# Hybrid sequence-mixing layer and squared-ReLU MLP with normalised residuals

A Trainium2 kernel in Tile, and a series of changes to it. Each change is traced through the code, then its result is given.

The kernel streams weight units of 1024 columns per partition through three `raw` slots, and `split` turns each but the first four, which are split in line, into a high and a low part, so that `mm3` forms an fp32 product from three TensorE matmuls. The input projections, the branch recurrences and the gates fill `merged`; the output projection, the row norm and the residual then give `h1`, whose scaled rows `u2` are transposed into `u2h` and `u2l`. The MLP takes the hidden columns in 16 pairs of 256, applies the squared ReLU in `up_out`, and sums seven formed products per group in `down_group` for all groups but the last, which the tail adds row block by row block. `prep` runs ahead of `unit()`, so the order in which `_layout` stacks units must equal the order of the `unit()` calls. Tracked accesses and slot releases order the engines, and `K` keeps marked instructions in program order.

## The inputs

The reference program's inputs, by name, type and shape:

~~~text
x: float32 [1, 512, 1024]
norm_mix_pre: float32 [1, 1024]
norm_mix_post: float32 [1, 1024]
norm_mlp_pre: float32 [1, 1024]
norm_mlp_post: float32 [1, 1024]
w_in: float32 [1, 1024, 6656]
lru_conv_w: float32 [1, 4, 256]
lru_conv_b: float32 [1, 256]
lru_w_a: float32 [1, 8, 32, 32]
lru_b_a: float32 [1, 256]
lru_w_x: float32 [1, 8, 32, 32]
lru_b_x: float32 [1, 256]
lru_lambda: float32 [1, 256]
pool_w: float32 [1, 4, 64, 64]
pool_scale: float32 [1, 256]
hgrn_lower_bound: float32 [1, 256]
hgrn_norm: float32 [1, 64]
sconv_w: float32 [1, 3, 256]
w_branch: float32 [1, 4, 256, 1024]
w_out: float32 [1, 1024, 1024]
w_up: float32 [1, 1024, 4096]
w_down: float32 [1, 4096, 1024]
~~~

## The kernel

This version passes the check below. Parts that the changes do not touch are left out, as marked.

~~~python
import math
from contextlib import ExitStack
import concourse.bass as bass
import concourse.tile as tile
from concourse import mybir
from concourse._compat import with_exitstack
F32 = mybir.dt.float32
F32R = mybir.dt.float32r
I32 = mybir.dt.int32
U8 = mybir.dt.uint8
AF = mybir.ActivationFunctionType
ALU = mybir.AluOpType
P = 128
T = 512
D = 1024
NK = D // P
NT = T // P
F = 4096
W = 256
EPS = 1e-6
CONV = 4
SCONV = 3
LRU_C = 8.0
WINS = (2, 4, 8, 16)
PAD = 16
TP = T + PAD
SLOT = {n: i for i, n in enumerate(
    ["a_x", "a_gate", "p_x", "c_q", "c_f", "c_i", "c_g", "s_b", "s_c", "s_x"])}
SLOT_ORDER = ["s_c", "s_x", "s_b", "p_x", "c_f", "c_q", "c_i", "c_g", "a_x", "a_gate"]
GATE_ORDER = [3, 1, 0, 2]
LEVELS = (1, 2, 4, 8, 16, 32, 64)
MASKED = (1, 2, 4, 8, 16)
GF = 4
NG = F // (GF * P)
PAR = {}
# ... lines 36 to 40 left out
NPAR = _o
@with_exitstack
def tile_hybrid_trunk(ctx: ExitStack, tc: tile.TileContext, x0, xT, xn, wts, dn, par, bd, cst, msk, gains, out):
    nc = tc.nc
    act, dve, pool, pe = nc.scalar, nc.vector, nc.gpsimd, nc.tensor
    cp = ctx.enter_context(tc.tile_pool(name="cp", bufs=1))
    up = ctx.enter_context(tc.tile_pool(name="up", bufs=4))
    sp = ctx.enter_context(tc.tile_pool(name="sp", bufs=3))
    rp = ctx.enter_context(tc.tile_pool(name="rp", bufs=3))
    wp = ctx.enter_context(tc.tile_pool(name="wp", bufs=6))
    npool = ctx.enter_context(tc.tile_pool(name="np", bufs=2))
    dp = ctx.enter_context(tc.tile_pool(name="dp", bufs=1, space=bass.MemoryType.DRAM))
    mix = ctx.enter_context(ExitStack())
    yp = mix.enter_context(tc.tile_pool(name="yp", bufs=8))
    ap_ = mix.enter_context(tc.tile_pool(name="ap", bufs=4))
    tp = mix.enter_context(tc.tile_pool(name="tp", bufs=10))
    cx_ = mix.enter_context(tc.tile_pool(name="cx", bufs=1))
    mixps = ctx.enter_context(ExitStack())
    mp = mixps.enter_context(tc.tile_pool(name="mp", bufs=4, space=bass.MemoryType.PSUM))
    qp = mixps.enter_context(tc.tile_pool(name="qp", bufs=4, space=bass.MemoryType.PSUM))
    K = tc.keep_in_program_order
    cnt = [0]
    def nm(s):
        cnt[0] += 1
        return f"{s}_{cnt[0]}"
    def t_tile(dt=F32):
        return tp.tile([P, 2 * TP], dt, tag="t", name=nm("t"))
    def t_full(dt=F32):
        return t_tile(dt)[:, : 2 * T].rearrange("p (c t) -> p c t", c=2)
    def t_pad():
        return t_tile().rearrange("p (c t) -> p c t", c=2)
    def s_tile(n=T):
        return sp.tile([P, T], F32, tag="s", name=nm("s"))[:, :n]
    def mm_bank():
        return mp.tile([P, T], F32, tag="mm", name=nm("mm"))
    def sm_bank():
        return qp.tile([P, T], F32, tag="sm", name=nm("sm"))
    def y_pair():
        r = []
        for s in ("hi", "lo"):
            r.append(yp.tile([P, 2 * T], F32R, tag="y", name=nm("y" + s)))
        return r
    par_s = cp.tile([P, 96], F32, name="par_s")
    ident = cp.tile([P, P], F32, name="ident")
    ones = cp.tile([P, P], F32R, name="ones")
    bd_h = cx_.tile([P, 6, P], F32R, name="bd_h")
    bd_l = cx_.tile([P, 6, P], F32R, name="bd_l")
    msk_s = cx_.tile([P, len(MASKED), 64], U8, name="msk_s")
    rstd_bc = cx_.tile([P, T], F32, name="rstd_bc")
    sbd = cx_.tile([P, 3, 2, P], F32, name="sbd")
    rst4 = cp.tile([P, NT], F32, name="rst4")
    mv4 = cp.tile([P, NT], F32, name="mv4")
    cp.tile([P, 40], F32, name="pad")
    def prm(n, i=0, w=1):
        o, _ = PAR[n]
        return par_s[:, o + i : o + i + w]
    x0t = cx_.tile([P, T + NK], F32, name="x0t")
    xt = [ap_.tile([P, 2, T], F32, tag="acc", name=nm("xt")) for _ in range(4)]
# ... lines 99 to 103 left out
    ORDER = (1, 7, 5, 6, 4, 2, 3)
    FORM = {1: 0, 2: 1, 4: 2, 7: 3, 5: 4, 6: 5, 3: 6}
    NMIX = 68
    items = [("u", i) for i in range(NMIX)]
    def more_units(n):
        m = sum(1 for x_ in items if x_[0] == "u")
        items.extend(("u", m + i) for i in range(n))
    more_units(6)
    for g in range(NG - 1):
        items.extend(("f", g, n) for n in range(7))
        if g < NG - 2:
            more_units(4)
    items[-2:-2] = [("u", None)] * 2
    more_units(GF)
    for n_, i_ in enumerate(j_ for j_, x_ in enumerate(items) if x_[0] == "u"):
        items[i_] = ("u", n_)
    NI = len(items)
    NU = wts.shape[0]
    SPARE = (66, 67)
    NFIRST = 4
    LATE = (5, 6, 7, 8, 9, 10, 72, 73)
    def xload(k):
        if k == 0:
            nc.sync.dma_start(x0t, x0)
        else:
            nc.sync.dma_start(xt[k // 2][:, k % 2], xT[k - 1])
    def load(n):
        while Wt.n_load < min(n, NU):
            i = Wt.n_load
            r = rp.tile([P, D], F32, tag="raw", name=nm("raw"))
            if i >= NFIRST:
                nc.sync.dma_start(r, wts[i])
            Wt.raw[i] = r
            Wt.n_load += 1
    def split(hi, lo, src, pin=False):
        a_ = act.activation(hi, src, AF.Copy)
        d_ = dve.tensor_tensor(lo, src, hi.bitcast(F32), ALU.subtract)
        if pin:
            K(a_)
            K(d_)
    def prep(n):
        while Wt.n_prep < min(n, NI):
            item = Wt.n_prep
            if items[item][0] == "f":
                Wt.hl[item] = form(*items[item][1:])
                Wt.n_prep += 1
                continue
            i = items[item][1]
            load(i + 1)
            r = Wt.raw.pop(i)
            if i in SPARE:
                hi, lo = (ap_.tile([P, D], F32R, tag="acc", name=nm("sp")) for _ in range(2))
            else:
                hi = wp.tile([P, D], F32R, tag="whi", name=nm("whi"))
                lo = wp.tile([P, D], F32R, tag="wlo", name=nm("wlo"))
            split(hi, lo, r, i in LATE)
            Wt.hl[item] = (hi, lo)
            Wt.n_prep += 1
            load(i + 3)
    ab = {}
    def load_ab(g, x):
        if g < NG - 1:
            r = fp_.tile([P, 2, D], F32, tag="ab", name=nm("ab"))
            nc.sync.dma_start(r, dn[g, x])
            ab[g, x] = r
    def form(g, n):
        p = ORDER[n]
        a, b = ab[g, 0], ab[g, 1]
        if n == 0:
            load_ab(g + 1, 0)
            x = xp.tile([P, 2, T], F32, tag="x", name=nm("x"))
            dve.tensor_tensor(x, a[:, :, T:], b[:, :, T:], ALU.add)
            ab[g, 7] = x
        if n == 1:
            x = xp.tile([P, 2, T], F32, tag="x", name=nm("x"))
# ... lines 179 to 184 left out
        if p == 4:
            dve.tensor_tensor(ab[g, 4], ab[g, 4], b[:, :, :T], ALU.add)
        src = {1: a[:, :, :T], 2: b[:, :, :T], 3: b[:, :, T:]}.get(p)
        if src is None:
            src = ab[g, p]
        hi = wp.tile([P, D], F32R, tag="whi", name=nm("fhi"))
        lo = wp.tile([P, D], F32R, tag="wlo", name=nm("flo"))
        split(hi.rearrange("p (j t) -> p j t", j=2), lo.rearrange("p (j t) -> p j t", j=2), src)
        return hi, lo
    use = [0]
    ahead = [4]
    WARM = 7
    def unit():
        i = use[0]
        use[0] += 1
        prep(i + ahead[0])
        return Wt.hl.pop(i)
    def mm3(ps, lh, ll, rh, rl, first, last):
        pe.matmul(ps, lh, rh, start=first, stop=False)
        pe.matmul(ps, lh, rl, start=False, stop=False)
        pe.matmul(ps, ll, rh, start=False, stop=last)
    def newton(y, v, shape_n):
        i1 = npool.tile([P, 32], I32, tag="ni", name=nm("ni"))[:, :shape_n]
        h = npool.tile([P, 32], F32, tag="nh", name=nm("nh"))[:, :shape_n]
        t = npool.tile([P, 32], F32, tag="nt", name=nm("nt"))[:, :shape_n]
        dve.tensor_scalar(i1, v.bitcast(I32), 1, None, ALU.logical_shift_right)
        dve.tensor_scalar(y.bitcast(I32), i1, -1, 0x5F3759DF, ALU.mult, ALU.add)
        dve.tensor_scalar(h, v, -0.5, None, ALU.mult)
        for _ in range(3):
            dve.tensor_tensor(t, y, y, ALU.mult)
            dve.tensor_tensor(t, t, h, ALU.mult)
            dve.scalar_tensor_tensor(y, t, 1.5, y, ALU.add, ALU.mult)
    uh = [up.tile([P, 4, T], F32R, tag="u", name=nm("uh")) for _ in range(2)]
    ul = [up.tile([P, 4, T], F32R, tag="u", name=nm("ul")) for _ in range(2)]
    def U(lst, k, a=0, b=T):
        return lst[k // 4][:, k % 4, a:b]
    def xhi(k):
        src = x0t[:, :T] if k == 0 else xt[k // 2][:, k % 2]
        g = x0t[:, T + k : T + k + 1]
        if k == 0:
            dve.tensor_scalar(U(uh, k), src, g, None, ALU.mult)
        else:
            act.activation(U(uh, k), src, AF.Copy, scale=g)
    def xlo(k):
        src = x0t[:, :T] if k == 0 else xt[k // 2][:, k % 2]
        g = x0t[:, T + k : T + k + 1]
        dve.scalar_tensor_tensor(U(ul, k), src, g, U(uh, k).bitcast(F32), ALU.mult, ALU.subtract)
    dve.memset(ones.bitcast(F32), 1.0)
    wrm = cp.tile([P, 1], F32, name="wrm")
    act.activation(wrm, ones[:, :1].bitcast(F32), AF.Sigmoid)
    load(2)
    def wload(q, i, o, e):
        q.dma_start(Wt.raw[i][:, o:e], wts[i, :, o:e])
    wload(nc.scalar, 0, 0, W)
    nc.scalar.dma_start(par_s[:, :NPAR], par)
# ... lines 240 to 249 left out
    for i in range(WARM):
        pe.matmul(wb[:, :P], ones.bitcast(F32), ones.bitcast(F32), start=True, stop=True)
    xload(4)
    load(3)
    wload(nc.sync, 2, 0, D)
    load(4)
    wload(nc.sync, 3, 0, D)
    for k in range(5, NK):
        xload(k)
    fw = [(wp.tile([P, D], F32R, tag="whi", name=nm("whi")), wp.tile([P, D], F32R, tag="wlo", name=nm("wlo")))
          for _ in range(NFIRST)]
    fr = [Wt.raw.pop(i) for i in range(NFIRST)]
    fb = [[mm_bank(), mm_bank()] for _ in range(2)]
    CUTS = {0: (0, W), 1: (W, 2 * W), 2: (2 * W, D), 4: (0, 2 * W), 6: (2 * W, D)}
    for k in range(NK):
        pair = (0, 1) if k < 4 else (2, 3)
        if k in CUTS:
            o, e = CUTS[k]
# ... lines 268 to 272 left out
        if k in CUTS:
            for i in pair:
                dve.tensor_tensor(fw[i][1][:, o:e], fr[i][:, o:e], fw[i][0][:, o:e].bitcast(F32), ALU.subtract)
        for wi, us_, first, last in ((0, uh, True, False), (0, ul, False, False), (1, uh, False, True)):
            for s_ in range(2):
                for c in range(2):
                    o_ = (k % 4) * W + c * P
                    pe.matmul(fb[s_][c], fw[pair[s_]][wi][:, o_ : o_ + P], U(us_, k),
                              start=first and k == 0, stop=last and k == NK - 1)
    b0, b1 = fb
    Wt.n_prep = use[0] = NFIRST
    xns = []
    def load_x(t):
        if t == 0:
            nc.sync.dma_start(ident, cst[0])
        xs = t_tile()[:, :D]
        nc.sync.dma_start(xs, xn[t])
        xns.append(xs)
    def load_consts():
        bd_s = t_tile()[:, : 6 * P].rearrange("p (j m) -> p j m", m=P)
        nc.sync.dma_start(bd_s, bd)
        split(bd_h, bd_l, bd_s)
        msk_f = s_tile(len(MASKED) * 64).rearrange("p (m t) -> p m t", t=64)
        nc.sync.dma_start(msk_f, msk)
        pool.tensor_copy(msk_s, msk_f)
        pool.memset(sbd, 0.0)
# ... lines 299 to 302 left out
    ssq = cx_.tile([P, NT], F32, name="ssq")
# ... lines 304 to 317 left out
    def bc_rstd(dg):
        ps = sm_bank()
        K(pe.matmul(ps, ones, dg[:, 0], start=True, stop=False))
        K(pe.matmul(ps, ones, dg[:, 1], start=False, stop=True))
        K(dve.tensor_copy(rstd_bc, ps))
    def slot_mm(bank=mm_bank, mid=None):
        bs = [bank(), bank()]
        for h in range(2):
            if h == 1 and mid:
                mid()
            wh, wl = unit()
            for kk in range(4):
                k = 4 * h + kk
                for c in range(2):
                    o = kk * W + c * P
                    mm3(bs[c], wh[:, o : o + P], wl[:, o : o + P], U(uh, k), U(ul, k), k == 0, k == NK - 1)
        return bs
    def evac(dst, ps):
        return dve.tensor_tensor(dst, ps, rstd_bc, ALU.mult)
    def emit_y(y):
        hi, lo = y_pair()
        split(hi, lo, y.rearrange("p c t -> p (c t)"))
        return (hi.rearrange("p (c t) -> p c t", c=2), lo.rearrange("p (c t) -> p c t", c=2))
# ... lines 341 to 344 left out
    def first_evacs():
        for c in range(2):
            dve.memset(cx[:, c, :PAD], 0.0)
        bc_rstd(dg)
        for c in range(2):
            K(evac(cx[:, c, PAD:], b0[c]))
        for c in range(2):
            K(evac(sx[:, c], b1[c]))
# ... lines 353 to 390 left out
    lbt = cx_.tile([P, 8], F32, name="lbt")
# ... lines 392 to 424 left out
    vz = cx_.tile([P, NT, 2, 192], F32, name="vz")
# ... lines 426 to 458 left out
    sTt = [yp.tile([P, 2 * T], F32, tag="y", name=nm("sT")) for _ in range(2)]
# ... lines 460 to 463 left out
    def lru_steps():
# ... lines 465 to 492 left out
        spt = cx_.tile([P, 16], F32, name="spt")
# ... lines 494 to 503 left out
        NS = 10
# ... lines 505 to 541 left out
    def hgrn_steps():
        def scores(B):
            bk = [sm_bank() for _ in range(2)]
            for ct in range(2):
                for c in range(NT):
                    cs = slice(c * P, c * P + P)
                    qo = qz[ct][:, :, cs].rearrange("k h (n e b) -> k h n e b", e=2, b=B)[:, :, :, 1]
                    pe.matmul(bk[ct][:, cs].rearrange("s (h n b) -> s h n b", h=2, b=B), kk_[:, ct, cs], qo,
                              start=True, stop=True)
            return bk
        def merge(bk, B):
            for e in range(2):
                sv = sTt[e].rearrange("s (g t) -> s g t", t=P)
# ... lines 555 to 579 left out
        ds_ = cx_.tile([P, 4 * NT], F32, name="ds_")
# ... lines 581 to 664 left out
        ms = cx_.tile([P, 16], F32, name="ms")
        rs = cx_.tile([P, 16], F32, name="rs")
# ... lines 667 to 682 left out
    def drain(*gens):
        for g in gens:
            for _ in g:
                pass
    lru = lru_steps()
    hg = hgrn_steps()
    def step(g):
        return next(g, True) is None
    acc = [ap_.tile([P, 2, T], F32, tag="acc", name=nm("acc")) for _ in range(4)]
    def accv(d):
        return acc[d // 2][:, d % 2]
    merged = [None] * 4
    for gi, k in enumerate(GATE_ORDER):
        if gi == 2:
            drain(lru)
# ... lines 698 to 700 left out
        for dh in range(2):
            gt = []
            for j in range(2):
                bs = slot_mm()
                for c in range(2):
                    g = s_tile()
                    evac(g, bs[c])
                    act.activation(g, g, AF.Sigmoid)
                    gt.append(g)
                    if gi == 0:
                        step(lru)
                    else:
                        step(hg)
                        step(hg)
                if j == 1:
                    wh, wl = unit()
                    wq = (wh, wl)
            for d4 in range(4):
                d = 4 * dh + d4
                pb = mm_bank()
                for c in range(2):
                    o = c * T + d4 * P
                    mm3(pb, wq[0][:, o : o + P], wq[1][:, o : o + P], yh[:, c], yl[:, c], c == 0, c == 1)
                if gi == 0:
                    dve.tensor_tensor(accv(d), pb, gt[d4], ALU.mult)
                else:
                    dve.tensor_tensor(gt[d4], pb, gt[d4], ALU.mult)
                    dve.tensor_tensor(accv(d), accv(d), gt[d4], ALU.add)
                if gi == 3:
# ... lines 730 to 732 left out
                    cs = slice((d % 2) * T, (d % 2) * T + T)
                    split(mh[:, cs], ml[:, cs], accv(d))
    gbc = []
    def load_gain(j):
        g = t_tile()[:, :D]
        nc.sync.dma_start(g, gains[j : j + 1, :].to_broadcast([P, D]))
        gbc.append(g)
    load_gain(0)
    load_gain(1)
    h1d = dp.tile([T, D], F32, name="h1d")
    h1 = []
    for t in range(NT):
        xs = t_tile()[:, :D]
        nc.sync.dma_start(xs, xn[t])
        h1.append(xs)
    def M(i, k, t):
        return merged[k // 2][i][:, (k % 2) * T + t * P : (k % 2) * T + t * P + P]
    e0 = [mm_bank() for _ in range(NT)]
    for ku in range(4):
        wh, wl = unit()
        for kk in range(2):
            k = 2 * ku + kk
            for t in range(NT):
                mm3(e0[t], M(0, k, t), M(1, k, t), wh[:, kk * T : kk * T + T], wl[:, kk * T : kk * T + T],
                    k == 0, k == NK - 1)
    wu = [unit() for _ in range(4)]
    stat = cp.tile([P, 8, 8], F32, name="stat")
    def sq_only(src, t, j):
        dm = s_tile(src.shape[-1])
        act.activation(dm, src, AF.Square, accum_out=stat[:, t, j : j + 1])
    def sq_sum(src, t, j, prev, col):
        sq_only(src, t, j)
        return sq_tot(t, j, prev, col)
    def sq_tot(t, j, prev, col):
        v = stat[:, t, col : col + 1]
        if prev is None:
            dve.tensor_scalar(v, stat[:, t, j : j + 1], 1.0 / D, EPS, ALU.mult, ALU.add)
        else:
            dve.scalar_tensor_tensor(v, stat[:, t, j : j + 1], 1.0 / D, prev, ALU.mult, ALU.add)
        return v
    def row_rstd(v, t, between=None):
        r = stat[:, t, 7:8]
        rt = npool.tile([P, 32], F32, tag="ni", name=nm("rt"))[:, :1]
        h = npool.tile([P, 32], F32, tag="nh", name=nm("nh"))[:, :1]
        w = npool.tile([P, 32], F32, tag="nt", name=nm("nt"))[:, :1]
        act.activation(rt, v, AF.Sqrt)
        dve.tensor_scalar(h, v, -0.5, None, ALU.mult)
        if between:
            between()
        dve.reciprocal(r, rt)
        dve.scalar_tensor_tensor(w, r, h, r, ALU.mult, ALU.mult)
        dve.scalar_tensor_tensor(r, w, 1.5, r, ALU.add, ALU.mult)
        return r
    e1 = [None] * NT
    u2 = [None] * NT
    def out_mm(t, mid=None):
        e1[t] = sm_bank()
        for k in range(NK):
            if k == 2 and mid:
                mid()
            wh, wl = wu[k // 2]
            cs = slice((k % 2) * T, (k % 2) * T + T)
            mm3(e1[t], M(0, k, t), M(1, k, t), wh[:, cs], wl[:, cs], k == 0, k == NK - 1)
    def chain0(t):
        u2[t] = t_tile()[:, :D]
        sq_sum(e0[t], t, 0, None, 2)
        dve.tensor_tensor(u2[t][:, :T], e0[t], gbc[0][:, :T], ALU.mult)
    def chain(t):
        sq = u2[t]
        v = sq_sum(e1[t], t, 1, stat[:, t, 2:3], 3)
        dve.tensor_tensor(sq[:, T:], e1[t], gbc[0][:, T:], ALU.mult)
        r = row_rstd(v, t)
        dve.scalar_tensor_tensor(h1[t], sq, r, h1[t], ALU.mult, ALU.add)
        nc.sync.dma_start(h1d[t * P : t * P + P, :], h1[t])
        dve.scalar_tensor_tensor(sq, h1[t], rst4[:, t : t + 1], gbc[1], ALU.mult, ALU.mult)
    def row_eps(t):
        e = sq_sum(h1[t][:, :T], t, 4, None, 6)
        sq_sum(h1[t][:, T:], t, 5, e, 6)
        dve.tensor_tensor(e, e, rst4[:, t : t + 1], ALU.mult)
        dve.tensor_tensor(e, e, rst4[:, t : t + 1], ALU.mult)
        dve.tensor_tensor(e, e, e, ALU.mult)
        dve.tensor_scalar(e, e, EPS, None, ALU.mult)
        dve.tensor_scalar(stat[:, t, 7:8], e, -0.5, None, ALU.mult)
    u2h = [None, None]
    u2l = [None, None]
    def trans(t, bank):
        tbs = []
        for j in range(2):
            tb = bank()
            for kk in range(4):
                K(pe.transpose(tb[:, kk * P : kk * P + P], u2[t][:, (4 * j + kk) * P : (4 * j + kk) * P + P], ident))
            tbs.append(tb.rearrange("p (k t) -> p k t", k=4))
        return tbs
    def put(t, j, tv):
        if u2h[j] is None:
            u2h[j] = up.tile([P, 4, T], F32R, tag="u", name=nm("u2h"))
            u2l[j] = up.tile([P, 4, T], F32R, tag="u", name=nm("u2l"))
        split(u2h[j][:, :, t * P : t * P + P], u2l[j][:, :, t * P : t * P + P], tv)
    for t in range(NT):
        chain0(t)
    for t in range(3):
        out_mm(t)
        chain(t)
    tb0 = trans(0, sm_bank)
    for j in range(2):
        put(0, j, tb0[j])
    def mid():
        tb1 = trans(1, mm_bank)
        for j in range(2):
            put(1, j, tb1[j])
    out_mm(3, mid)
    chain(3)
    mixps.close()
    bp = ctx.enter_context(tc.tile_pool(name="bp", bufs=2, space=bass.MemoryType.PSUM, reuse_waits="tile"))
    dq = ctx.enter_context(tc.tile_pool(name="dq", bufs=2, space=bass.MemoryType.PSUM, reuse_waits="tile"))
    def up_bank():
        return bp.tile([P, 2, T], F32, tag="ub", name=nm("ub"))
    def dn_bank():
        return dq.tile([P, 2, T], F32, tag="db", name=nm("db"))
    def up_mm(bk, w, h, a, b):
        wh, wl = w
        for kk in range(4):
            k = 4 * h + kk
            for c in range(2):
                o = kk * W + c * P
                mm3(bk[:, c, a:b], wh[:, o : o + P], wl[:, o : o + P],
                    U(u2h, k, a, b), U(u2l, k, a, b), k == 0, k == NK - 1)
    HT = T // 2
    NPAIR = 2 * NG
    hid = {}
    def up_out(pair, bk):
        q = hp.tile([P, 2, T], F32, tag="h", name=nm("q"))
        act.activation(q, bk, AF.Relu)
        act.activation(q, q, AF.Square)
        if pair == NPAIR - 1:
            hl = fp_.tile([P, 2, 4, HT], F32R, tag="ab", name=nm("ahl"))
            hi, lo = hl[:, 0], hl[:, 1]
        else:
            hi = fa.tile([P, 7, HT], F32R, tag="fa", name=nm("ahi"))
            lo = fa.tile([P, 7, HT], F32R, tag="fa", name=nm("alo"))
        b = q.rearrange("p c (h t) -> p (c h) t", h=2)
        if pair >= NPAIR - 2:
            split(hi[:, :4], lo[:, :4], b)
        else:
            s = hp.tile([P, 4, HT], F32, tag="h", name=nm("s4"))
            dve.tensor_tensor(s[:, 0:2], b[:, 0::3], b[:, 1:2].to_broadcast([P, 2, HT]), ALU.subtract)
            dve.tensor_tensor(s[:, 2], b[:, 0], s[:, 1], ALU.add)
            dve.tensor_tensor(s[:, 3], s[:, 2], b[:, 2], ALU.subtract)
            split(hi[:, 0], lo[:, 0], b[:, 0])
            split(hi[:, 1:3], lo[:, 1:3], b[:, 2:4])
            split(hi[:, 3:], lo[:, 3:], s)
        hid[pair] = (hi, lo)
    bks = [up_bank(), up_bank()]
    us = {}
    ahead[0] = 2
    for h in range(2):
        for s in range(2):
            us[s, h] = unit()
            up_mm(bks[s], us[s, h], h, 0, 256)
            if (s, h) in ((1, 0), (0, 1)):
                t = 2 if h == 0 else 3
                tb = dn_bank()
                for k in range(NK):
                    pe.transpose(tb[:, k // 4, (k % 4) * P : (k % 4) * P + P], u2[t][:, k * P : k * P + P], ident)
                for j in range(2):
                    put(t, j, tb[:, j].rearrange("p (k t) -> p k t", k=4))
    mix.close()
    fa = ctx.enter_context(tc.tile_pool(name="fa", bufs=6, reuse_waits="tile"))
    ma = ctx.enter_context(tc.tile_pool(name="ma", bufs=3, reuse_waits="tile"))
    mb = ctx.enter_context(tc.tile_pool(name="mb", bufs=2, reuse_waits="tile"))
    hp = ctx.enter_context(tc.tile_pool(name="hp", bufs=3, reuse_waits="tile"))
    fp_ = ctx.enter_context(tc.tile_pool(name="fp", bufs=3, reuse_waits="tile"))
    xp = ctx.enter_context(tc.tile_pool(name="xp", bufs=2, reuse_waits="tile"))
    load_ab(0, 0)
    load_ab(0, 1)
    for s in range(2):
        for h in range(2):
            up_mm(bks[s], us[s, h], h, 256, T)
        up_out(s, bks[s])
    ahead[0] = 4
    for t in range(NT):
        row_eps(t)
    def up_pair(pair):
        bk = up_bank()
        for h in range(2):
            up_mm(bk, unit(), h, 0, T)
        up_out(pair, bk)
    macc = {}
    rows = []
    HOME = {1: (0, 0), 3: (0, 1), 4: (1, 0), 5: (1, 1)}
    SUB = ALU.subtract
    COMB = {6: ((6, 6, 1, SUB), (7, 6, 7, SUB), (6, 6, 5, SUB), (5, 7, 5, SUB)), 4: ((4, 4, 7, SUB),),
            2: ((1, 1, 2, ALU.add),), 3: ((3, 6, 3, SUB),)}
    def down_group(g):
        aa = (hid.pop(2 * g), hid.pop(2 * g + 1))
        for n, p in enumerate(ORDER):
            if g == NG - 2 and n == 5:
                up_pair(NPAIR - 1)
            wh, wl = unit()
            ps = dn_bank()
            f = FORM[p]
            for tt in range(2):
                o = tt * P
                for j in range(2):
                    ah, al = aa[j]
                    mm3(ps[:, tt], ah[:, f, o : o + P], al[:, f, o : o + P],
                        wh[:, j * T : j * T + T], wl[:, j * T : j * T + T], j == 0, j == 1)
            if g == 0:
                if p in HOME:
                    i, h = HOME[p]
                    while len(rows) <= i:
                        rows.append(mb.tile([P, 2, 2, T], F32, tag="mb", name=nm("rows")))
                    macc[p] = rows[i][:, :, h]
                else:
                    macc[p] = ma.tile([P, 2, T], F32, tag="ma", name=nm("macc"))
                act.activation(macc[p], ps, AF.Copy)
            else:
                dve.tensor_tensor(macc[p], macc[p], ps, ALU.add)
            if g == NG - 2:
                for o, x, y, op in COMB.get(p, ()):
                    dve.tensor_tensor(macc[o], macc[x], macc[y], op)
    def cm(t, a, b):
        return rows[t // 2][:, t % 2].rearrange("p h t -> p (h t)")[:, a:b]
    up_pair(2)
    for g in range(NG - 1):
        down_group(g)
        if g < NG - 2:
            up_pair(2 * g + 3)
            up_pair(2 * g + 4)
    hr = []
    for i in range(2):
        r = fp_.tile([P, 2, D], F32, tag="ab", name=nm("hr"))
        nc.sync.dma_start(r, h1d[2 * i * P : 2 * i * P + 2 * P, :].rearrange("(t p) d -> p t d", p=P))
        hr.append(r)
    g2 = xp.tile([P, D], F32, tag="x", name=nm("g2"))
    nc.sync.dma_start(g2, gains[2:3, :].to_broadcast([P, D]))
    mgs = {}
    def gain(t, a, b):
        K(dve.tensor_tensor(mgs[t][:, a:b], cm(t, a, b), g2[:, a:b], ALU.mult))
    def half(t, r, a, b):
        m = mgs[t][:, a:b]
        K(dve.scalar_tensor_tensor(m, m, r, hr[t // 2][:, t % 2, a:b], ALU.mult, ALU.add))
        eng = nc.scalar if t == NT - 1 and b == D else nc.sync
        eng.dma_start(out[t * P : t * P + P, a:b], m)
    def add_sq(t, pi, a, b, ps):
        m = cm(t, a, b)
        K(dve.tensor_tensor(m, m, ps, ALU.add))
        dm = rp.tile([P, D], F32, tag="raw", name=nm("dm"))[:, : b - a]
        K(act.activation(dm, m, AF.Square, accum_out=stat[:, 4 + t, pi : pi + 1]))
    def tot(t, pi, e, both=True):
        v, h = (stat[:, 4 + t, i + pi : i + pi + 1] for i in (3, 5))
        K(dve.scalar_tensor_tensor(v, stat[:, 4 + t, pi : pi + 1], 1.0 / D, e[0], ALU.mult, ALU.add))
        if both:
            K(dve.tensor_scalar(h, v, -0.5, None, ALU.mult))
        return v, h
    def root(t, pi, e):
        ss = stat[:, 4 + t, pi : pi + 1]
        rt, h, w = (npool.tile([P, 32], F32, tag=g, name=nm(g))[:, :1] for g in ("ni", "nh", "nt"))
        K(act.activation(rt, ss, AF.Sqrt, scale=1.0 / D, bias=e[0]))
        K(dve.scalar_tensor_tensor(h, ss, -0.5 / D, e[1], ALU.mult, ALU.add))
        return rt, h, w
    def rec(t, rhw):
        rt, h, w = rhw
        r = stat[:, 4 + t, 7:8]
        K(dve.reciprocal(r, rt))
        K(dve.scalar_tensor_tensor(w, r, h, r, ALU.mult, ALU.mult))
        K(dve.scalar_tensor_tensor(r, w, 1.5, r, ALU.add, ALU.mult))
        return r
    us = [unit() for _ in range(GF)]
    aa = [[x_[:, :4].rearrange("p (c h) t -> p c (h t)", c=2) for x_ in hid.pop(NPAIR - 2 + s)] for s in range(2)]
    def row_mm(t, a, b, ps):
        for j in range(GF):
            wh, wl = us[j]
            hh, hl = (x_[:, j % 2, t * P : t * P + P] for x_ in aa[j // 2])
            K(pe.matmul(ps, hh, wh[:, a:b], start=j == 0, stop=False))
            K(pe.matmul(ps, hh, wl[:, a:b], start=False, stop=False))
            K(pe.matmul(ps, hl, wh[:, a:b], start=False, stop=j == GF - 1))
    bks = [dn_bank() for _ in range(NT)]
    last = ((0, T, bks[3][:, 0]), (T, T + 256, bks[3][:, 1, :256]), (T + 256, D, up_bank()[:, 0, :256]))
    for t in range(3):
        for h in range(2):
            row_mm(t, h * T, h * T + T, bks[t][:, h])
    for p_ in last:
        row_mm(3, *p_)
    eps = [(stat[:, t, 6:7], stat[:, t, 7:8]) for t in range(NT)]
    for t in range(NT):
        mgs[t] = hp.tile([P, D], F32, tag="h", name=nm("mg"))
    for t in range(2):
        add_sq(t, 0, 0, D, bks[t].rearrange("p h t -> p (h t)"))
        gain(t, 0, D)
        rhw = root(t, 0, eps[t])
        if t == 1:
            add_sq(2, 0, 0, T, bks[2][:, 0])
        half(t, rec(t, rhw), 0, D)
    gain(2, 0, T)
    v2 = tot(2, 0, eps[2])
    add_sq(2, 1, T, D, bks[2][:, 1])
    gain(2, T, D)
    rhw = root(2, 1, v2)
    add_sq(3, 0, *last[0])
    r2 = rec(2, rhw)
    add_sq(3, 1, *last[1])
    gain(3, 0, T)
    v3 = tot(3, 0, eps[3], False)
    add_sq(3, 2, *last[2])
    v3 = tot(3, 1, v3)
    half(2, r2, 0, D)
    rhw = root(3, 2, v3)
    gain(3, T, D)
    r3 = rec(3, rhw)
    half(3, r3, 0, T + 256)
    half(3, r3, T + 256, D)
def _layout(inp):
    import numpy as np
    a = {k: np.asarray(v) for k, v in inp.items()}
    f4 = np.float32
    x = a["x"][0]
    xt = x.T.reshape(NK, P, T)
    x0 = np.concatenate([xt[0], a["norm_mix_pre"][0].reshape(NK, P).T], axis=1)
    xt = xt[1:]
    xn = x.reshape(NT, P, D)
    wi = a["w_in"][0].reshape(2, 4, P, 26, W)
    wb = a["w_branch"][0].reshape(4, 2, P, 2, T)
    wo = a["w_out"][0].reshape(4, 2, P, 2, T)
    wu = a["w_up"][0].reshape(2, 4, P, 16, W)
    wd = a["w_down"][0].reshape(32, P, D)
    units = []
    def slot(w, s):
        for h in range(2):
            units.append(w[h, :, :, s].transpose(1, 0, 2).reshape(P, D))
    for n in SLOT_ORDER:
        slot(wi, SLOT[n])
    units[1], units[2] = units[2], units[1]
    for k in GATE_ORDER:
        for dh in range(2):
            for j in range(2):
                slot(wi, 10 + 4 * k + 2 * dh + j)
            units.append(wb[k, :, :, dh].transpose(1, 0, 2).reshape(P, D))
    for eh in range(2):
        for ku in range(4):
            units.append(wo[ku, :, :, eh].transpose(1, 0, 2).reshape(P, D))
    def upg(g):
        n = len(units)
        for s in range(2):
            slot(wu, 2 * g + s)
        if g == 0:
            units[n + 1], units[n + 2] = units[n + 2], units[n + 1]
    upg(0)
    for g in range(1, NG):
        upg(g)
    for j in range(GF):
        units.append(wd[GF * (NG - 1) + j])
    wts = np.stack(units)
    dn = wd.reshape(NG, 2, 2, P, D)[: NG - 1].transpose(0, 2, 3, 1, 4)
    def cols(v):
        return v.reshape(-1, 2, P).transpose(2, 0, 1).reshape(P, -1)
    win = np.repeat(np.array(WINS), 64)
    pos = np.arange(1, PAD + 1)
    corr = (win[:, None] / np.minimum(pos[None, :], win[:, None])).astype(f4)
    par = np.concatenate([
        cols(a["lru_conv_w"][0]), cols(a["lru_conv_b"]), cols(a["lru_b_a"]), cols(a["lru_b_x"]),
        cols(a["lru_lambda"]), cols(a["pool_scale"]), cols(a["hgrn_lower_bound"]),
        np.concatenate([a["hgrn_norm"][0], a["hgrn_norm"][0]])[:, None],
        cols(a["sconv_w"][0]),
        cols((1.0 / win).astype(f4)),
        corr.reshape(2, P, PAD).transpose(1, 0, 2).reshape(P, 2 * PAD),
        (np.arange(P)[:, None] // 64 == np.arange(2)[None, :]).astype(f4),
    ], axis=1)
    def blocks(w):
        n, b = w.shape[0], w.shape[1]
        o = np.zeros((2, P, P), f4)
        for i in range(n):
            c, r = divmod(i * b, P)
            o[c, r : r + b, r : r + b] = w[i]
        return o
    bd = np.concatenate([blocks(a["lru_w_a"][0]), blocks(a["lru_w_x"][0]), blocks(a["pool_w"][0])]).transpose(1, 0, 2)
    s = np.arange(P)[:, None]
    msk = []
    for B in MASKED:
        odd = np.arange(P)[(np.arange(P) // B) % 2 == 1][None, :]
        msk.append(s // B == odd // B - 1)
    msk = np.stack(msk).transpose(1, 0, 2).astype(f4)
    cst = np.eye(P, dtype=f4)[None]
    gains = np.concatenate([a["norm_mix_post"], a["norm_mlp_pre"], a["norm_mlp_post"]])
    return [x0, xt, xn, wts, dn, par, bd, cst, msk, gains]
def kernel(**inputs):
# ... lines 1119 to 1122 left out
    from concourse.bass_utils import run_bass_kernel_spmd as _run
    nc = _bacc.Bacc("TRN2", target_bir_lowering=False, num_devices=1, dynamic_dma_scratch_size=1024)
    arrays, args = {}, []
    names = ["x0", "xt", "xn", "wts", "dn", "par", "bd", "cst", "msk", "gains"]
    for name, a in zip(names, _layout(inputs)):
        a = _np.ascontiguousarray(a)
        arrays[f"in_{name}_dram"] = a
        args.append(nc.dram_tensor(f"in_{name}_dram", a.shape, _mybir.dt.from_np(a.dtype), kind="ExternalInput").ap())
    args.append(nc.dram_tensor("out_0_dram", (T, D), _mybir.dt.float32, kind="ExternalOutput").ap())
    with _tile.TileContext(nc, schedule_with_timeline_sim=True) as tc:
        tile_hybrid_trunk(tc, *args)
    r = _run(nc, [arrays], core_ids=[0])
    return r.results[0]["out_0_dram"].reshape(1, T, D)
~~~

## The check

Each version is built for the chip and then run in the instruction-level simulator with its race detector on. The run must end, and the outputs must be finite and agree with the reference within bounds. A version can fail by a data race (a PSUM bank conflict among them), a semaphore race, a deadlock, NaN or inf, wrong values, a read of memory that it has not written, or a refusal by the build. The simulator fills memory that was never written with NaN and refuses most reads of bytes that still belong to an earlier tile. Tile gives a tile its slot at its first write; tiles of one tag take their slots in the order in which the code first writes them, while other ready work may be reordered; a deadlock over slots is found when the kernel is built.

## Change 1, to the kernel above

~~~diff
--- before.py
+++ after.py
@@ -191,6 +191,7 @@
         lo = wp.tile([P, D], F32R, tag="wlo", name=nm("flo"))
         split(hi.rearrange("p (j t) -> p j t", j=2), lo.rearrange("p (j t) -> p j t", j=2), src)
         return hi, lo
+    HT = T // 2
     use = [0]
     ahead = [4]
     WARM = 7
@@ -757,11 +758,13 @@
                     k == 0, k == NK - 1)
     wu = [unit() for _ in range(4)]
     stat = cp.tile([P, 8, 8], F32, name="stat")
-    def sq_only(src, t, j):
+    def sq_only(src, t, j, pin=False):
         dm = s_tile(src.shape[-1])
-        act.activation(dm, src, AF.Square, accum_out=stat[:, t, j : j + 1])
-    def sq_sum(src, t, j, prev, col):
-        sq_only(src, t, j)
+        a_ = act.activation(dm, src, AF.Square, accum_out=stat[:, t, j : j + 1])
+        if pin:
+            K(a_)
+    def sq_sum(src, t, j, prev, col, pin=False):
+        sq_only(src, t, j, pin)
         return sq_tot(t, j, prev, col)
     def sq_tot(t, j, prev, col):
         v = stat[:, t, col : col + 1]
@@ -806,8 +809,8 @@
         nc.sync.dma_start(h1d[t * P : t * P + P, :], h1[t])
         dve.scalar_tensor_tensor(sq, h1[t], rst4[:, t : t + 1], gbc[1], ALU.mult, ALU.mult)
     def row_eps(t):
-        e = sq_sum(h1[t][:, :T], t, 4, None, 6)
-        sq_sum(h1[t][:, T:], t, 5, e, 6)
+        e = sq_sum(h1[t][:, :T], t, 4, None, 6, True)
+        sq_sum(h1[t][:, T:], t, 5, e, 6, True)
         dve.tensor_tensor(e, e, rst4[:, t : t + 1], ALU.mult)
         dve.tensor_tensor(e, e, rst4[:, t : t + 1], ALU.mult)
         dve.tensor_tensor(e, e, e, ALU.mult)
@@ -849,15 +852,14 @@
         return bp.tile([P, 2, T], F32, tag="ub", name=nm("ub"))
     def dn_bank():
         return dq.tile([P, 2, T], F32, tag="db", name=nm("db"))
-    def up_mm(bk, w, h, a, b):
+    def up_mm(bk, w, h, a, b, ks=(0, 4)):
         wh, wl = w
-        for kk in range(4):
+        for kk in range(*ks):
             k = 4 * h + kk
             for c in range(2):
                 o = kk * W + c * P
                 mm3(bk[:, c, a:b], wh[:, o : o + P], wl[:, o : o + P],
                     U(u2h, k, a, b), U(u2l, k, a, b), k == 0, k == NK - 1)
-    HT = T // 2
     NPAIR = 2 * NG
     hid = {}
     def up_out(pair, bk):
@@ -882,20 +884,24 @@
             split(hi[:, 1:3], lo[:, 1:3], b[:, 2:4])
             split(hi[:, 3:], lo[:, 3:], s)
         hid[pair] = (hi, lo)
+    def half_trans(t):
+        for j in range(2):
+            tb = dn_bank()
+            for kk in range(4):
+                c = (4 * j + kk) * P
+                pe.transpose(tb[:, 0, kk * P : kk * P + P], u2[t][:, c : c + P], ident)
+            put(t, j, tb[:, 0].rearrange("p (k t) -> p k t", k=4))
     bks = [up_bank(), up_bank()]
-    us = {}
     ahead[0] = 2
+    us = []
     for h in range(2):
-        for s in range(2):
-            us[s, h] = unit()
-            up_mm(bks[s], us[s, h], h, 0, 256)
-            if (s, h) in ((1, 0), (0, 1)):
-                t = 2 if h == 0 else 3
-                tb = dn_bank()
-                for k in range(NK):
-                    pe.transpose(tb[:, k // 4, (k % 4) * P : (k % 4) * P + P], u2[t][:, k * P : k * P + P], ident)
-                for j in range(2):
-                    put(t, j, tb[:, j].rearrange("p (k t) -> p k t", k=4))
+        us.append(unit())
+        for q in range(2):
+            up_mm(bks[0], us[h], h, 0, HT, (2 * q, 2 * q + 2))
+            if (h, q) in ((0, 1), (1, 0)):
+                half_trans(2 + h)
+    for t in range(NT):
+        row_eps(t)
     mix.close()
     fa = ctx.enter_context(tc.tile_pool(name="fa", bufs=6, reuse_waits="tile"))
     ma = ctx.enter_context(tc.tile_pool(name="ma", bufs=3, reuse_waits="tile"))
@@ -905,13 +911,13 @@
     xp = ctx.enter_context(tc.tile_pool(name="xp", bufs=2, reuse_waits="tile"))
     load_ab(0, 0)
     load_ab(0, 1)
-    for s in range(2):
-        for h in range(2):
-            up_mm(bks[s], us[s, h], h, 256, T)
-        up_out(s, bks[s])
+    for h in range(2):
+        up_mm(bks[0], us[h], h, HT, T)
+    up_out(0, bks[0])
+    for h in range(2):
+        up_mm(bks[1], unit(), h, 0, T)
+    up_out(1, bks[1])
     ahead[0] = 4
-    for t in range(NT):
-        row_eps(t)
     def up_pair(pair):
         bk = up_bank()
         for h in range(2):
~~~

The change computes the first column half of pair 0 alone before `mix.close()`, splits the transposes into `half_trans`, computes pair 1 whole afterwards, and moves `row_eps` earlier with pinned squares. Two things are to be checked: whether `row_eps` finds `h1`, `rst4` and its `stat` columns final at its new place, and whether `_layout` stacks the first four `w_up` units in the order `unit()` now consumes them.

`chain(t)` writes `h1[t]` in `dve.scalar_tensor_tensor(h1[t], sq, r, h1[t], ALU.mult, ALU.add)` and itself reads `rst4[:, t : t + 1]` in its last line. All four chains stand above the new `row_eps` loop. In `stat`, `chain0` writes columns 0 and 2, `chain` writes 1, 3 and 7, and `row_eps` writes 4, 5, 6 and then 7, after `r` in column 7 has scaled `sq` for `h1[t]`. The accesses are tracked in that order, so this place holds.

`slot` appends h = 0 and then h = 1 of one slot. `upg(0)` then runs `units[n + 1], units[n + 2] = units[n + 2], units[n + 1]`, so the stack reads (s, h) = (0, 0), (1, 0), (0, 1), (1, 1). The new code takes the first two units as `us[0]` and `us[1]`, both for `bks[0]`.

`us[1]` therefore holds slot 1's K rows 0 to 511, and `up_mm` multiplies it by `U(u2h, k, a, b)` for k = 4 to 7. `bks[1]` gets slot 0's rows 512 to 1023 for k = 0 to 3. Pairs 0 and 1, 512 hidden columns, are finite but wrong for every token.

Verdict: it gives wrong values.

Result: the version gave wrong values.

~~~text
output 0 (1, 512, 1024): relative error 2.093e-01 (under 2e-2 is asked for); farthest at (0, 128, 831): 3.173415184020996 for 1.2468093633651733
~~~

## Change 2, to the kernel above

~~~diff
--- before.py
+++ after.py
@@ -827,12 +827,14 @@
         if u2h[j] is None:
             u2h[j] = up.tile([P, 4, T], F32R, tag="u", name=nm("u2h"))
             u2l[j] = up.tile([P, 4, T], F32R, tag="u", name=nm("u2l"))
-        split(u2h[j][:, :, t * P : t * P + P], u2l[j][:, :, t * P : t * P + P], tv)
+        split(u2h[j][:, :, t * P : t * P + P], u2l[j][:, :, t * P : t * P + P], tv, t > 1)
     for t in range(NT):
         chain0(t)
     for t in range(3):
         out_mm(t)
         chain(t)
+        if t:
+            row_eps(t - 1)
     tb0 = trans(0, sm_bank)
     for j in range(2):
         put(0, j, tb0[j])
@@ -841,10 +843,12 @@
         for j in range(2):
             put(1, j, tb1[j])
     out_mm(3, mid)
+    row_eps(2)
     chain(3)
     mixps.close()
     bp = ctx.enter_context(tc.tile_pool(name="bp", bufs=2, space=bass.MemoryType.PSUM, reuse_waits="tile"))
-    dq = ctx.enter_context(tc.tile_pool(name="dq", bufs=2, space=bass.MemoryType.PSUM, reuse_waits="tile"))
+    dqs = ctx.enter_context(ExitStack())
+    dq = dqs.enter_context(tc.tile_pool(name="dq", bufs=2, space=bass.MemoryType.PSUM, reuse_waits="tile"))
     def up_bank():
         return bp.tile([P, 2, T], F32, tag="ub", name=nm("ub"))
     def dn_bank():
@@ -974,7 +978,7 @@
         K(dve.scalar_tensor_tensor(m, m, r, hr[t // 2][:, t % 2, a:b], ALU.mult, ALU.add))
         eng = nc.scalar if t == NT - 1 and b == D else nc.sync
         eng.dma_start(out[t * P : t * P + P, a:b], m)
-    def add_sq(t, pi, a, b, ps):
+    def add_sq(pi, t, a, b, ps):
         m = cm(t, a, b)
         K(dve.tensor_tensor(m, m, ps, ALU.add))
         dm = rp.tile([P, D], F32, tag="raw", name=nm("dm"))[:, : b - a]
@@ -1007,38 +1011,51 @@
             K(pe.matmul(ps, hh, wh[:, a:b], start=j == 0, stop=False))
             K(pe.matmul(ps, hh, wl[:, a:b], start=False, stop=False))
             K(pe.matmul(ps, hl, wh[:, a:b], start=False, stop=j == GF - 1))
-    bks = [dn_bank() for _ in range(NT)]
-    last = ((0, T, bks[3][:, 0]), (T, T + 256, bks[3][:, 1, :256]), (T + 256, D, up_bank()[:, 0, :256]))
-    for t in range(3):
-        for h in range(2):
-            row_mm(t, h * T, h * T + T, bks[t][:, h])
-    for p_ in last:
-        row_mm(3, *p_)
+    dqs.close()
+    tq = ctx.enter_context(tc.tile_pool(name="tq", bufs=4, space=bass.MemoryType.PSUM, reuse_waits="tile"))
+    def piece(t, a, b, bank=None):
+        bank = tq.tile([P, T], F32, tag="tb", name=nm("tb")) if bank is None else bank
+        return t, a, b, bank[:, : b - a]
+    pcs = []
+    for t in range(NT):
+        for a, b in ((0, T), (T, D)) if t < NT - 1 else ((0, T), (T, T + 256), (T + 256, D)):
+            p_ = piece(t, a, b, up_bank()[:, 0] if len(pcs) in (0, 1, 6, 7) else None)
+            pcs.append(p_)
+            row_mm(*p_)
+    r20, r21, r30, r31, r32 = pcs[4:]
     eps = [(stat[:, t, 6:7], stat[:, t, 7:8]) for t in range(NT)]
     for t in range(NT):
         mgs[t] = hp.tile([P, D], F32, tag="h", name=nm("mg"))
-    for t in range(2):
-        add_sq(t, 0, 0, D, bks[t].rearrange("p h t -> p (h t)"))
-        gain(t, 0, D)
-        rhw = root(t, 0, eps[t])
-        if t == 1:
-            add_sq(2, 0, 0, T, bks[2][:, 0])
-        half(t, rec(t, rhw), 0, D)
+    add_sq(0, *pcs[0])
+    gain(0, 0, T)
+    v0 = tot(0, 0, eps[0])
+    add_sq(1, *pcs[1])
+    gain(0, T, D)
+    r0 = rec(0, root(0, 1, v0))
+    add_sq(0, *pcs[2])
+    half(0, r0, 0, D)
+    gain(1, 0, T)
+    v1 = tot(1, 0, eps[1])
+    add_sq(1, *pcs[3])
+    gain(1, T, D)
+    r1 = rec(1, root(1, 1, v1))
+    add_sq(0, *r20)
+    half(1, r1, 0, D)
     gain(2, 0, T)
     v2 = tot(2, 0, eps[2])
-    add_sq(2, 1, T, D, bks[2][:, 1])
+    add_sq(1, *r21)
     gain(2, T, D)
     rhw = root(2, 1, v2)
-    add_sq(3, 0, *last[0])
     r2 = rec(2, rhw)
-    add_sq(3, 1, *last[1])
+    add_sq(0, *r30)
+    half(2, r2, 0, D)
+    add_sq(1, *r31)
+    v3 = tot(3, 0, eps[3], False)
     gain(3, 0, T)
-    v3 = tot(3, 0, eps[3], False)
-    add_sq(3, 2, *last[2])
+    add_sq(2, *r32)
     v3 = tot(3, 1, v3)
-    half(2, r2, 0, D)
+    gain(3, T, D)
     rhw = root(3, 2, v3)
-    gain(3, T, D)
     r3 = rec(3, rhw)
     half(3, r3, 0, T + 256)
     half(3, r3, T + 256, D)
@@ -1061,7 +1078,14 @@
         for h in range(2):
             units.append(w[h, :, :, s].transpose(1, 0, 2).reshape(P, D))
     for n in SLOT_ORDER:
-        slot(wi, SLOT[n])
+        if n == "c_g":
+            continue
+        if n != "c_i":
+            slot(wi, SLOT[n])
+            continue
+        for u in range(4):
+            w = wi[u // 2, 2 * (u % 2) : 2 * (u % 2) + 2]
+            units.append(np.concatenate([w[:, :, SLOT["c_i"]], w[:, :, SLOT["c_g"]]], axis=2).transpose(1, 0, 2).reshape(P, D))
     units[1], units[2] = units[2], units[1]
     for k in GATE_ORDER:
         for dh in range(2):
@@ -1071,15 +1095,8 @@
     for eh in range(2):
         for ku in range(4):
             units.append(wo[ku, :, :, eh].transpose(1, 0, 2).reshape(P, D))
-    def upg(g):
-        n = len(units)
-        for s in range(2):
-            slot(wu, 2 * g + s)
-        if g == 0:
-            units[n + 1], units[n + 2] = units[n + 2], units[n + 1]
-    upg(0)
-    for g in range(1, NG):
-        upg(g)
+    for s in range(2 * NG):
+        slot(wu, s)
     for j in range(GF):
         units.append(wd[GF * (NG - 1) + j])
     wts = np.stack(units)
~~~

The change adds early `row_eps` calls for t = 0 to 2 among the chains, gives the last down group single-bank pieces from `tq` and `up_bank`, and restacks the `c_i`/`c_g` and `w_up` units in `_layout`. Two things are to be checked: whether the merged `c_i`/`c_g` units hold columns where the kernel's reads expect them, and whether the first four `w_up` units are stacked in the order that fills `us[s, h]`.

In the version it starts from, `slot(wi, SLOT[n])` gives a slot two units, each of four K chunks by 256 columns. `slot_mm` reads a unit that way: `o = kk * W + c * P` for kk 0 to 3, against `k = 4 * h + kk`. The diff makes units 12 to 15 two K chunks by 512 columns, 256 of `c_i` and then 256 of `c_g`, and leaves `slot_mm` as it was. In unit 12, k = 1 takes columns 256 to 511 as chunk 1 of `c_i`, where chunk 0 of `c_g` now lies. Two projections are mixed into one sum.

The loop around `us[s, h] = unit()` runs h outside and s inside: (0, 0), (1, 0), (0, 1), (1, 1). `for s in range(2 * NG):` stacks (0, 0), (0, 1), (1, 0), (1, 1). So `us[1, 0]` holds slot 0's rows 512 to 1023 and `us[0, 1]` holds slot 1's rows 0 to 511.

This is a second fault. Units 12 to 15 are consumed before units 68 to 71, so the mixed projections come first. Every unit keeps its shape and every byte of it is written, so the output is finite and wrong.

Verdict: it gives wrong values.

Result: the version gave wrong values.

~~~text
output 0 (1, 512, 1024): relative error 8.230e-01 (under 2e-2 is asked for); farthest at (0, 93, 402): 3.0938024520874023 for -3.7389779090881348
~~~

## Change 3, to the kernel above

~~~diff
--- before.py
+++ after.py
@@ -977,71 +977,50 @@
     def add_sq(t, pi, a, b, ps):
         m = cm(t, a, b)
         K(dve.tensor_tensor(m, m, ps, ALU.add))
-        dm = rp.tile([P, D], F32, tag="raw", name=nm("dm"))[:, : b - a]
-        K(act.activation(dm, m, AF.Square, accum_out=stat[:, 4 + t, pi : pi + 1]))
-    def tot(t, pi, e, both=True):
-        v, h = (stat[:, 4 + t, i + pi : i + pi + 1] for i in (3, 5))
-        K(dve.scalar_tensor_tensor(v, stat[:, 4 + t, pi : pi + 1], 1.0 / D, e[0], ALU.mult, ALU.add))
-        if both:
-            K(dve.tensor_scalar(h, v, -0.5, None, ALU.mult))
-        return v, h
-    def root(t, pi, e):
-        ss = stat[:, 4 + t, pi : pi + 1]
+        K(act.activation(s_tile(b - a), m, AF.Square, accum_out=stat[:, 4 + t, pi : pi + 1]))
+    def tot(t, pi):
+        prev = stat[:, t, 6:7] if pi == 0 else stat[:, 4 + t, 2 + pi : 3 + pi]
+        v = stat[:, 4 + t, 3 + pi : 4 + pi]
+        K(dve.scalar_tensor_tensor(v, stat[:, 4 + t, pi : pi + 1], 1.0 / D, prev, ALU.mult, ALU.add))
+        return v
+    def root(v):
         rt, h, w = (npool.tile([P, 32], F32, tag=g, name=nm(g))[:, :1] for g in ("ni", "nh", "nt"))
-        K(act.activation(rt, ss, AF.Sqrt, scale=1.0 / D, bias=e[0]))
-        K(dve.scalar_tensor_tensor(h, ss, -0.5 / D, e[1], ALU.mult, ALU.add))
+        K(act.activation(rt, v, AF.Sqrt))
+        K(dve.tensor_scalar(h, v, -0.5, None, ALU.mult))
         return rt, h, w
-    def rec(t, rhw):
+    def finish(t, rhw, cut):
         rt, h, w = rhw
         r = stat[:, 4 + t, 7:8]
         K(dve.reciprocal(r, rt))
         K(dve.scalar_tensor_tensor(w, r, h, r, ALU.mult, ALU.mult))
         K(dve.scalar_tensor_tensor(r, w, 1.5, r, ALU.add, ALU.mult))
-        return r
+        half(t, r, 0, cut)
+        if cut < D:
+            half(t, r, cut, D)
     us = [unit() for _ in range(GF)]
     aa = [[x_[:, :4].rearrange("p (c h) t -> p c (h t)", c=2) for x_ in hid.pop(NPAIR - 2 + s)] for s in range(2)]
-    def row_mm(t, a, b, ps):
-        for j in range(GF):
-            wh, wl = us[j]
-            hh, hl = (x_[:, j % 2, t * P : t * P + P] for x_ in aa[j // 2])
-            K(pe.matmul(ps, hh, wh[:, a:b], start=j == 0, stop=False))
-            K(pe.matmul(ps, hh, wl[:, a:b], start=False, stop=False))
-            K(pe.matmul(ps, hl, wh[:, a:b], start=False, stop=j == GF - 1))
-    bks = [dn_bank() for _ in range(NT)]
-    last = ((0, T, bks[3][:, 0]), (T, T + 256, bks[3][:, 1, :256]), (T + 256, D, up_bank()[:, 0, :256]))
-    for t in range(3):
-        for h in range(2):
-            row_mm(t, h * T, h * T + T, bks[t][:, h])
-    for p_ in last:
-        row_mm(3, *p_)
-    eps = [(stat[:, t, 6:7], stat[:, t, 7:8]) for t in range(NT)]
+    prev = None
     for t in range(NT):
+        bk = dn_bank()
+        pieces = [(0, T, bk[:, 0]), (T, D, bk[:, 1])]
+        if t == NT - 1:
+            pieces[1:] = [(T, T + 256, bk[:, 1, :256]), (T + 256, D, up_bank()[:, 0, :256])]
+        for a, b, ps in pieces:
+            for j in range(GF):
+                wh, wl = us[j]
+                hh, hl = (x_[:, j % 2, t * P : t * P + P] for x_ in aa[j // 2])
+                K(pe.matmul(ps, hh, wh[:, a:b], start=j == 0, stop=False))
+                K(pe.matmul(ps, hh, wl[:, a:b], start=False, stop=False))
+                K(pe.matmul(ps, hl, wh[:, a:b], start=False, stop=j == GF - 1))
         mgs[t] = hp.tile([P, D], F32, tag="h", name=nm("mg"))
-    for t in range(2):
-        add_sq(t, 0, 0, D, bks[t].rearrange("p h t -> p (h t)"))
-        gain(t, 0, D)
-        rhw = root(t, 0, eps[t])
-        if t == 1:
-            add_sq(2, 0, 0, T, bks[2][:, 0])
-        half(t, rec(t, rhw), 0, D)
-    gain(2, 0, T)
-    v2 = tot(2, 0, eps[2])
-    add_sq(2, 1, T, D, bks[2][:, 1])
-    gain(2, T, D)
-    rhw = root(2, 1, v2)
-    add_sq(3, 0, *last[0])
-    r2 = rec(2, rhw)
-    add_sq(3, 1, *last[1])
-    gain(3, 0, T)
-    v3 = tot(3, 0, eps[3], False)
-    add_sq(3, 2, *last[2])
-    v3 = tot(3, 1, v3)
-    half(2, r2, 0, D)
-    rhw = root(3, 2, v3)
-    gain(3, T, D)
-    r3 = rec(3, rhw)
-    half(3, r3, 0, T + 256)
-    half(3, r3, T + 256, D)
+        for pi, (a, b, ps) in enumerate(pieces):
+            add_sq(t, pi, a, b, ps)
+            if pi == 0 and prev:
+                finish(t - 1, prev, D)
+            gain(t, a, b)
+            v = tot(t, pi)
+        prev = root(v)
+    finish(NT - 1, prev, T + 256)
 def _layout(inp):
     import numpy as np
     a = {k: np.asarray(v) for k, v in inp.items()}
~~~

The change rewrites the tail as one loop over row blocks, squares into `s_tile` scratch, sums pieces through `tot`, and finishes each block during the next. Two things are to be checked: whether `tot` chains the `stat` columns so that `root` receives every piece plus the epsilon term once, and whether the pinned order frees the `dn_bank` and `mgs` slots before later blocks first write them.

`add_sq` puts piece `pi`'s sum of squares in column `pi` of `stat[:, 4 + t]`. `tot` writes column 3 + `pi`; its `prev` is `stat[:, t, 6:7]` for piece 0 and column 2 + `pi` otherwise. With two pieces the chain is 6, 3, 4; for t = 3 it is 6, 3, 4, 5. `root` receives the last `v`, which holds each piece once and the epsilon term once. Column 7 of `stat[:, 4 + t]` takes only `r`. A piece is at most 512 wide, so `s_tile(b - a)` covers it.

`dn_bank` has two slots for four tiles. The readers of block t's tile are the `dve.tensor_tensor(m, m, ps, ALU.add)` lines of iteration t, so block 2 reuses block 0's slot after readers that stand two iterations earlier. `hp` has three slots. `mgs[3]` is first written by `gain(3, 0, T)`, and the last access to `mgs[0]` is the store in `finish(0, ...)`, called in iteration 1. `root` tiles have two slots per tag, and `finish(t - 1, prev, D)` precedes `root` of block t. Every pinned instruction waits only on lines above it.

Verdict: it passes the check.

Result: the version passed the check.

## Change 4, to the kernel above

~~~diff
--- before.py
+++ after.py
@@ -191,6 +191,7 @@
         lo = wp.tile([P, D], F32R, tag="wlo", name=nm("flo"))
         split(hi.rearrange("p (j t) -> p j t", j=2), lo.rearrange("p (j t) -> p j t", j=2), src)
         return hi, lo
+    HT = T // 2
     use = [0]
     ahead = [4]
     WARM = 7
@@ -199,10 +200,14 @@
         use[0] += 1
         prep(i + ahead[0])
         return Wt.hl.pop(i)
-    def mm3(ps, lh, ll, rh, rl, first, last):
-        pe.matmul(ps, lh, rh, start=first, stop=False)
-        pe.matmul(ps, lh, rl, start=False, stop=False)
-        pe.matmul(ps, ll, rh, start=False, stop=last)
+    def mm3(ps, lh, ll, rh, rl, first, last, pin=False):
+        a_ = pe.matmul(ps, lh, rh, start=first, stop=False)
+        b_ = pe.matmul(ps, lh, rl, start=False, stop=False)
+        c_ = pe.matmul(ps, ll, rh, start=False, stop=last)
+        if pin:
+            K(a_)
+            K(b_)
+            K(c_)
     def newton(y, v, shape_n):
         i1 = npool.tile([P, 32], I32, tag="ni", name=nm("ni"))[:, :shape_n]
         h = npool.tile([P, 32], F32, tag="nh", name=nm("nh"))[:, :shape_n]
@@ -759,7 +764,7 @@
     stat = cp.tile([P, 8, 8], F32, name="stat")
     def sq_only(src, t, j):
         dm = s_tile(src.shape[-1])
-        act.activation(dm, src, AF.Square, accum_out=stat[:, t, j : j + 1])
+        K(act.activation(dm, src, AF.Square, accum_out=stat[:, t, j : j + 1]))
     def sq_sum(src, t, j, prev, col):
         sq_only(src, t, j)
         return sq_tot(t, j, prev, col)
@@ -775,7 +780,7 @@
         rt = npool.tile([P, 32], F32, tag="ni", name=nm("rt"))[:, :1]
         h = npool.tile([P, 32], F32, tag="nh", name=nm("nh"))[:, :1]
         w = npool.tile([P, 32], F32, tag="nt", name=nm("nt"))[:, :1]
-        act.activation(rt, v, AF.Sqrt)
+        K(act.activation(rt, v, AF.Sqrt))
         dve.tensor_scalar(h, v, -0.5, None, ALU.mult)
         if between:
             between()
@@ -849,15 +854,14 @@
         return bp.tile([P, 2, T], F32, tag="ub", name=nm("ub"))
     def dn_bank():
         return dq.tile([P, 2, T], F32, tag="db", name=nm("db"))
-    def up_mm(bk, w, h, a, b):
+    def up_mm(bk, w, h, a, b, ks=(0, 4), pin=False):
         wh, wl = w
-        for kk in range(4):
+        for kk in range(*ks):
             k = 4 * h + kk
             for c in range(2):
                 o = kk * W + c * P
                 mm3(bk[:, c, a:b], wh[:, o : o + P], wl[:, o : o + P],
-                    U(u2h, k, a, b), U(u2l, k, a, b), k == 0, k == NK - 1)
-    HT = T // 2
+                    U(u2h, k, a, b), U(u2l, k, a, b), k == 0, k == NK - 1, pin)
     NPAIR = 2 * NG
     hid = {}
     def up_out(pair, bk):
@@ -882,20 +886,24 @@
             split(hi[:, 1:3], lo[:, 1:3], b[:, 2:4])
             split(hi[:, 3:], lo[:, 3:], s)
         hid[pair] = (hi, lo)
+    def half_trans(t):
+        for j in range(2):
+            tb = dn_bank()
+            for kk in range(4):
+                c = (4 * j + kk) * P
+                pe.transpose(tb[:, 0, kk * P : kk * P + P], u2[t][:, c : c + P], ident)
+            put(t, j, tb[:, 0].rearrange("p (k t) -> p k t", k=4))
     bks = [up_bank(), up_bank()]
-    us = {}
     ahead[0] = 2
+    us = []
     for h in range(2):
-        for s in range(2):
-            us[s, h] = unit()
-            up_mm(bks[s], us[s, h], h, 0, 256)
-            if (s, h) in ((1, 0), (0, 1)):
-                t = 2 if h == 0 else 3
-                tb = dn_bank()
-                for k in range(NK):
-                    pe.transpose(tb[:, k // 4, (k % 4) * P : (k % 4) * P + P], u2[t][:, k * P : k * P + P], ident)
-                for j in range(2):
-                    put(t, j, tb[:, j].rearrange("p (k t) -> p k t", k=4))
+        us.append(unit())
+        for q in range(2):
+            up_mm(bks[0], us[h], h, 0, HT, (2 * q, 2 * q + 2))
+            if (h, q) in ((0, 1), (1, 0)):
+                half_trans(2 + h)
+    for t in range(NT):
+        row_eps(t)
     mix.close()
     fa = ctx.enter_context(tc.tile_pool(name="fa", bufs=6, reuse_waits="tile"))
     ma = ctx.enter_context(tc.tile_pool(name="ma", bufs=3, reuse_waits="tile"))
@@ -905,13 +913,13 @@
     xp = ctx.enter_context(tc.tile_pool(name="xp", bufs=2, reuse_waits="tile"))
     load_ab(0, 0)
     load_ab(0, 1)
-    for s in range(2):
-        for h in range(2):
-            up_mm(bks[s], us[s, h], h, 256, T)
-        up_out(s, bks[s])
+    for h in range(2):
+        up_mm(bks[0], us[h], h, HT, T)
+    up_out(0, bks[0])
+    for h in range(2):
+        up_mm(bks[1], unit(), h, 0, T)
+    up_out(1, bks[1])
     ahead[0] = 4
-    for t in range(NT):
-        row_eps(t)
     def up_pair(pair):
         bk = up_bank()
         for h in range(2):
@@ -1071,15 +1079,8 @@
     for eh in range(2):
         for ku in range(4):
             units.append(wo[ku, :, :, eh].transpose(1, 0, 2).reshape(P, D))
-    def upg(g):
-        n = len(units)
-        for s in range(2):
-            slot(wu, 2 * g + s)
-        if g == 0:
-            units[n + 1], units[n + 2] = units[n + 2], units[n + 1]
-    upg(0)
-    for g in range(1, NG):
-        upg(g)
+    for s in range(2 * NG):
+        slot(wu, s)
     for j in range(GF):
         units.append(wd[GF * (NG - 1) + j])
     wts = np.stack(units)
~~~

The change pins the `Square` of `sq_only` and the `Sqrt` of `row_rstd`, computes pair 0's first column half before `mix.close()` and pair 1 whole afterwards, moves `row_eps` earlier, and stacks `w_up` units slot by slot. Two things are to be checked: whether `_layout`'s unit order equals the order of the `unit()` calls, and whether `bks[0]`'s `0:HT` sums complete before `HT:T` matmuls with `start=True` reach the same banks.

`slot(wu, s)` appends h = 0 and then h = 1, and the new loop runs s from 0 to 15, so the stack is (s, h) = (0, 0), (0, 1), (1, 0), (1, 1) and so on. `us.append(unit())` takes two units for `bks[0]` with h 0 and 1, `up_mm(bks[1], unit(), h, 0, T)` takes the next two, and each `up_pair` takes two more in pair order. The orders are equal.

`bks[0]` is two banks, one per `c`, since 512 fp32 values fill 2 KiB. The calls with `(2 * q, 2 * q + 2)` cover k 0 to 7 once on columns `0:HT`; the `HT:T` calls come later in the code. Same-bank accesses to one tile are ordered, and the Trainium skill's page "TensorE: Matmul & The Clock Gate" states that matmuls complete in program order. Its "PSUM — Partial Sum Buffer" page states that the first matmul's flag clears written bits over the bank, not data, so the closed sums stay.

`half_trans` fills tokens 256 to 511 before `HT:T` reads them. Its four tiles use two `dq` slots, each freed by its own `put`. The pinned activations read only what lines above them produced.

Verdict: it passes the check.

Result: the version passed the check.
